# A change to a kernel

A Trainium2 kernel in Tile. Each change is traced through the code before it is run; then its result is given, and at the end why.

## The inputs

From the reference program:

~~~python
D_MODEL = 1024
BATCH = 1
SEQ = 256
DEPTH = 2
N_META = 16
D_MIX = D_MODEL
ATTN_WIDTH = D_MIX // 2
CONV_CH = D_MIX - ATTN_WIDTH
N_ATTN_HEADS = 4
V_HEAD_DIM = ATTN_WIDTH // N_ATTN_HEADS
HEAD_DIM = V_HEAD_DIM // 2
QK_WIDTH = N_ATTN_HEADS * 2 * HEAD_DIM
IN_WIDTH = 2 * QK_WIDTH + ATTN_WIDTH + 2 * CONV_CH
CONV_WIDTH = 31
D_FF = -(-8 * D_MODEL // (3 * 256)) * 256
ROPE_THETA = 10000.0
Q_BLOCK = 128
NORM_EPS = 1e-5
DEPTH_2 = 1
GDN_HEADS = 8
GDN_DK = 128
GDN_DV = 128
GDN_CONV = 4
GDN_CHUNK = 64
DIL_PATTERN = ((128, 1), (512, 4), (2048, 16))
DIL_HEADS_PER_GROUP = 4
DIL_HD = 128
DIL_BLOCK = 128
N_EXPERTS = 64
TOP_K = 8
N_GROUPS = 8
TOPK_GROUPS = 4
D_EXPERT = 256
D_SHARED = 256
ROUTE_SCALE = 2.5
MOE_TOKEN_BLOCK = 512
EPS = 1e-6
GDN_QK_W = GDN_HEADS * GDN_DK
GDN_V_W = GDN_HEADS * GDN_DV
N_DIL_GROUPS = len(DIL_PATTERN)
DIL_HEADS = N_DIL_GROUPS * DIL_HEADS_PER_GROUP
DIL_W = DIL_HEADS * DIL_HD
DIL_OUT_W = DIL_HEADS_PER_GROUP * DIL_HD
def setup_inputs(seed=0):
    out = dict(first_inputs(seed))
    for name, value in second_inputs(seed + 1).items():
        if name != "x":
            out[name + "_2"] = value
    return out
def setup_inputs(seed=0):
    import zlib
    import numpy as np
    out = dict(_drawn_inputs(seed))
    spreads = {}
    factors = {'gdn_norm_g_2': 3.454, 'dil_q_norm_g_2': 6.506, 'dil_k_norm_g_2': 4.086}
    for name, (base, spread) in spreads.items():
        noise = np.random.default_rng([zlib.crc32(name.encode()), seed]).standard_normal(out[name].shape)
        drawn = base * np.exp(spread * noise) if base else spread * noise
        out[name] = __import__('jax').numpy.asarray(drawn.astype(out[name].dtype))
    for name, factor in factors.items():
        out[name] = (out[name] * factor).astype(out[name].dtype)
    return out
~~~

## The kernel

This version passes the check below. Parts that the changes do not touch are left out, as marked.

~~~python
import math
from contextlib import ExitStack
import numpy as np
import concourse.bass as bass
import concourse.tile as tile
from concourse import mybir
from concourse._compat import with_exitstack
F32 = mybir.dt.float32
F32R = mybir.dt.float32r
I32 = mybir.dt.int32
AF = mybir.ActivationFunctionType
OP = mybir.AluOpType
NM, S, D = 16, 256, 1024
T = NM + S
QT = ((0, 16), (16, 128), (144, 128))
KC = D // 128
DFF = 2816
NF = DFF // 128
CW = 31
NEG = -1e30
PRI = 200
FIRST = 2000
LAM0 = [0.8 - 0.6 * math.exp(-0.3 * l) for l in range(2)]
EARLY = 1500
TAPS = ((0, 31),)
GQ, GK, GV, GZ, GB, DQ, DK, DV, GA, GBB = 0, 1024, 2048, 3072, 4096, 4112, 5648, 7184, 8720, 9744
BIG = 1e6
GROUPS = ((4, 64), (4, 64), (8, 32), (2, 128), (8, 32), (2, 128), (8, 32), (2, 128), (4, 64), (4, 64), (4, 64), (4, 64), (2, 128), (8, 32))
RANK = {128: 4, 64: 12, 32: 32}
CAP = np.array([64] * 4 + [128] * 8 + [64] * 20 + [32] * 32)
RING = ("xa",) * 3 + ("raw",) * 3 + ("hi",) * 3 + ("lo",) * 3 + ("xb",) * 3 + ("xc",)
SHG = 5
HG = 4
def blobs():
# ... lines 35 to 49 left out
    ang = np.tile(pos[None, :] * inv[:, None], (4, 1)).astype(f)
# ... lines 51 to 63 left out
    c3["tri8"] = np.tile((np.arange(8)[None, :] < np.arange(8)[:, None]).reshape(1, 64), (128, 1))
    c3["slot"] = np.tile(np.arange(128)[None, :] + 1 - BIG, (128, 1))
    e = np.arange(64)
    key = 63 - e + np.where(e < 4, (4 - e) * 1e5, 0)
    c3["key"] = np.tile(key[None, :], (128, 1))
# ... lines 69 to 78 left out
BLOBS = blobs()
def dap(src, off, dims):
    return bass.AP(tensor=src.tensor, offset=src.offset + off, ap=dims)
def body(tc, I, out, dbg=None, stages=("b1", "mix", "moe")):
    ctx = ExitStack()
    with ctx:
        K(ctx, tc, I, out, dbg or {}).run(stages)
class K:
    def __init__(s, ctx, tc, I, out, dbg):
        s.ctx, s.tc, s.nc, s.I, s.out, s.dbg = ctx, tc, tc.nc, I, out, dbg
# ... lines 89 to 91 left out
        s.V, s.A, s.PE, s.G, s.SP = nc.vector, nc.scalar, nc.tensor, nc.gpsimd, nc.sync
        s.cp = ctx.enter_context(tc.tile_pool(name="cp", bufs=1))
        s.wp = ctx.enter_context(tc.tile_pool(name="wp", bufs=1))
        s.hp = ctx.enter_context(tc.tile_pool(name="hp", bufs=1))
        s.bp_ = ctx.enter_context(ExitStack())
        s.bp = s.bp_.enter_context(tc.tile_pool(name="bp", bufs=1, reuse_waits="tile"))
        s.pp_ = ctx.enter_context(ExitStack())
        s.pp = s.pp_.enter_context(tc.tile_pool(name="pp", bufs=1, space=bass.MemoryType.PSUM))
    def big(s, i, dt=F32, shape=(6144,)):
        return s.bp.tile([128, *shape], dt, name="big" + "ab"[i])
    def mm(s):
        return s.pm() if s.late else s.pp.tile([128, 512], F32, name="mm", bufs=3)
    def ax(s):
        return s.pm() if s.late else s.pp.tile([128, 512], F32, name="ax", bufs=3)
    def dx(s):
        return s.pp.tile([128, 512], F32, name="dx", bufs=2)
    def consts(s, pool, i):
        arr, off = BLOBS[i]
        t = pool.tile([128, arr.shape[1]], F32, name=f"blob{i}")
        s.SP.dma_start(t, s.I[f"blob{i}"])
        return {k: t[:, o:o + n] for k, (o, n) in off.items()}
    def weights(s, src, r0, nk, c0, split=True, ld=None):
        with s.tc.high_priority(offset=PRI):
            ld = ld or src.ap[-2][0]
            raw = s.wp.tile([128, 8, 256], F32, name="raw", bufs=s.nraw)
            s.SP.dma_start(raw[:, :nk], dap(src, r0 * ld + c0, [[ld, 128], [128 * ld, nk], [1, 256]]))
            if not split:
                return raw
            hi = s.wp.tile([128, 8, 256], F32R, name="hi", bufs=s.nhi)
            lo = s.wp.tile([128, 8, 256], F32R, name="lo", bufs=s.nhi)
            h2 = (nk + 1) // 2
            for a, b in ((0, h2), (h2, nk)):
                s.A.copy(hi[:, a:b], raw[:, a:b])
                s.V.tensor_tensor(lo[:, a:b], raw[:, a:b], hi[:, a:b].bitcast(F32), op=OP.subtract)
            return hi, lo
    def mm3(s, ps, w, k, c, x, kx, t0, n, start, stop):
        a, b = w[0][:, k, c:c + 128], w[1][:, k, c:c + 128]
        xh, xl = x[0][:, kx, t0:t0 + n], x[1][:, kx, t0:t0 + n]
        s.PE.matmul(ps[:, :n], a, xh, start=start, stop=False)
        s.PE.matmul(ps[:, :n], a, xl, start=False, stop=False)
        s.PE.matmul(ps[:, :n], b, xh, start=False, stop=stop)
    def block2(s, wb, x, t0, n):
        ps = [s.mm(), s.mm()]
        tot, i = sum(nk for _, nk, _ in wb), 0
        for w, nk, k0 in wb:
            for k in range(nk):
                for p, c in zip(ps, (0, 128)):
                    s.mm3(p, w, k, c, x, k0 + k, t0, n, i == 0, i == tot - 1)
                i += 1
        return ps
    def tok2(s, w, x):
        ps = [s.mm(), s.mm()]
        for k in range(KC):
            for i, p in enumerate(ps):
                sl = slice(128 * i, 128 * i + 128)
                xh, xl = x[0][:, k, sl], x[1][:, k, sl]
                s.PE.matmul(p[:, :256], xh, w[0][:, k], start=(k == 0), stop=False)
                s.PE.matmul(p[:, :256], xh, w[1][:, k], start=False, stop=False)
                s.PE.matmul(p[:, :256], xl, w[0][:, k], start=False, stop=(k == KC - 1))
        return ps
    def rsqrt(s, out, in_, eps, scale):
        s.A.activation(out, in_, AF.Sqrt, bias=eps[:out.shape[0]], scale=scale)
        s.V.reciprocal(out, out)
    def columns(s, pool, to, names, eng, **kw):
        n = sum(r for _, r in names)
        pv = pool.tile([128, 128], F32, name="pv_" + names[0][0], **kw)
        po, o = {}, 0
        for nme, r in names:
            eng.dma_start(pv[o:o + r, :], dap(s.I[nme], 0, [[128, r], [1, 128]]))
            po[nme] = o
            o += r
        t = s.ax()
        s.PE.transpose(t[:, :n], pv[:n], s.C["ident"][:n, :n])
        pc = to.tile([128, n], F32, name="pc_" + names[0][0])
        s.V.tensor_copy(pc, t[:, :n])
        return {nme: pc[:, po[nme]:po[nme] + r] for nme, r in names}
    def run(s, stages):
        s.moe_next = "moe" in stages
        tc, cp, V = s.tc, s.cp, s.V
        with tc.high_priority(offset=FIRST):
            s.C = s.consts(cp, 0)
        s.eps5 = cp.tile([128, 1], F32, name="eps5")
        V.memset(s.eps5, 1e-5)
        s.eps6 = cp.tile([128, 1], F32, name="eps6")
        V.memset(s.eps6, 1e-6)
        if "b1" in stages:
            with tc.tile_pool(name="ap1", bufs=1) as s.ap:
                s.first_block()
        elif "mix" in stages:
            s.h = s.hp.tile([128, KC, T], F32, name="h", bufs=2)
# ... lines 182 to 184 left out
        if "mix" in stages:
            with tc.tile_pool(name="ap2", bufs=1, reuse_waits="tile") as s.ap:
                s.mixer()
        elif "moe" in stages:
            s.mod = cp.tile([128, 6, KC], F32, name="mod")
            s.SP.dma_start(s.mod, s.I["mod_in"])
            s.gf = cp.tile([128, KC], F32, name="gf")
            s.SP.dma_start(s.gf, s.I["gf_in"])
            s.xm = s.hp.tile([128, KC, T], F32, name="xm", tag="h", bufs=2)[:, :, :S]
            s.SP.dma_start(s.xm, s.I["xm_in"])
            with tc.tile_pool(name="ap2", bufs=1, reuse_waits="tile") as s.ap:
# ... lines 196 to 199 left out
        if "moe" in stages:
# ... lines 201 to 203 left out
            s.xp = s.ctx.enter_context(tc.tile_pool(name="xp", bufs=1, reuse_waits="tile"))
            s.pp = s.ctx.enter_context(tc.tile_pool(name="pq", bufs=1, space=bass.MemoryType.PSUM, reuse_waits="tile"))
            s.ap = s.ctx.enter_context(tc.tile_pool(name="ap3", bufs=1, reuse_waits="tile"))
            s.moe()
    def norm_in(s, h, g, t0, n):
        ap, A, V = s.ap, s.A, s.V
        xh = ap.tile([128, KC, T], F32R, name="xh")
        xl = ap.tile([128, KC, T], F32R, name="xl")
        ss = s.ax()
        sl = slice(t0, t0 + n)
        for k in range(KC):
# ... lines 215 to 217 left out
            sq = ap.tile([128, T], F32, name="sq", bufs=3)
            A.activation(sq[:, :n], h[:, k, sl], AF.Square)
            s.PE.matmul(ss[:, :n], s.C["ones"], sq[:, :n], start=(k == 0), stop=(k == KC - 1))
        r = ap.tile([128, T], F32, name="rstd", bufs=2)
        s.rsqrt(r[:, sl], ss[:, :n], s.eps5, 1.0 / D)
        return (xh, xl), r
    def first_params(s):
        I, V, A, PE, ap, ident = s.I, s.V, s.A, s.PE, s.ap, s.C["ident"]
        cwr = ap.tile([124, 2, 128], F32, name="cwr", tag="at", bufs=4)
        for l in range(2):
            s.G.dma_start(cwr[:, l, :], dap(I["conv_w"], l * CW * 512, [[128, 124], [1, 128]]))
        cw = ap.tile([128, 2, 124], F32, name="cw")
# ... lines 230 to 233 left out
        lamv = ap.tile([128, 4, 2, 64], F32, name="lamv", tag="vf", bufs=2)
        for i, nme in enumerate(("lam_q1", "lam_k1", "lam_q2", "lam_k2")):
            s.G.dma_start(lamv[:, i], dap(I[nme], 0, [[0, 128], [64, 2], [1, 64]]))
        lsum = ap.tile([128, 2, 2], F32, name="lsum")
        lscr = ap.tile([128, 64], F32, name="lscr")
# ... lines 239 to 243 left out
        nlam = ap.tile([128, 2], F32, name="nlam")
        V.tensor_tensor(nlam, lsum[:, 1], lsum[:, 0], op=OP.subtract)
        for l in range(2):
            V.tensor_scalar(nlam[:, l:l + 1], nlam[:, l:l + 1], -LAM0[l], None, op0=OP.add)
        return cw, nlam
    def first_block(s):
        nc, I, V, A, PE, SP, ap, cp = s.nc, s.I, s.V, s.A, s.PE, s.SP, s.ap, s.cp
        C, ident = dict(s.C), s.C["ident"]
        xin = s.big(0, F32, (2, D))
        xm = s.big(1, F32, (D,))[:NM]
        with s.tc.high_priority(offset=FIRST):
            for o in range(0, D, D // 2):
                SP.dma_start(xin[:, :, o:o + D // 2], dap(I["x"], o, [[D, 128], [128 * D, 2], [1, D // 2]]))
            SP.dma_start(xm, I["meta_tokens"])
            P = s.columns(ap, ap, (("norm1_g", 16),), SP, tag="scr", bufs=3)
        h = s.hp.tile([128, KC, T], F32, name="h", bufs=2)
        for k in range(KC):
            p = s.ax()
            ks = slice(k * 128, (k + 1) * 128)
            PE.transpose(p[:, 0:NM], xm[:, ks], ident[:NM, :NM])
            for i in range(2):
                PE.transpose(p[:, NM + i * 128:NM + (i + 1) * 128], xin[:, i, ks], ident)
            V.tensor_copy(h[:, k], p[:, :T])
        s.scr, s.row = dict(tag="scr", bufs=3), dict(tag="qraw", bufs=2)
        for l in range(2):
            w_in = I["w_in"][l]
            tq = NM if l else 0
            nq = T - tq
            x, r = s.norm_in(h, P["norm1_g"][:, 8 * l:8 * l + 8], 0, T)
            if l == 0:
                C.update(s.consts(ap, 1))
                P.update(s.columns(ap, ap, (("norm2_g", 16), ("b_glu", 16), ("conv_b", 8), ("conv_ln_g", 8), ("conv_ln_b", 8),
                                            ("subln_g", 2)), s.G, tag="scr", bufs=3))
                subg = ap.tile([128, 2], F32, name="subg")
                hbg = ap.tile([128, 2, 4], F32, name="hbg")
                hlg = ap.tile([128, 8], F32, name="hlg")
                hlb = ap.tile([128, 8], F32, name="hlb")
# ... lines 281 to 286 left out
                s.ada()
            s1 = s.big(0, F32, (NF * T,))
            s2 = s.big(1, F32, (NF * T,))
            def sub(t, o, a):
                return t[:, o:o + a * T].rearrange("p (a b) -> p a b", a=a)
            nz = 4 * (CW - 1 + T)
            z = s1[:, :nz].rearrange("p (a b) -> p a b", a=4)
            acc = sub(s1, nz, 4)
            cat = sub(s2, 0, KC)
            V.memset(z[:, :, :CW - 1], 0.0)
            for b in range(2):
# ... lines 298 to 301 left out
                for j in range(2):
                    c = 2 * b + j
                    a1 = ap.tile([128, T], F32, name="a1", bufs=2)
                    g1 = ap.tile([128, T], F32, name="g1", bufs=2)
                    V.tensor_tensor(a1, pa[j][:, :T], r, op=OP.mult)
                    V.tensor_tensor(g1, pg[j][:, :T], r, op=OP.mult)
                    A.activation(g1, g1, AF.Tanh, bias=hbg[:, l, c:c + 1], scale=0.5)
                    A.activation(a1, a1, AF.Identity, bias=P["b_glu"][:, 8 * l + c:8 * l + c + 1])
                    V.scalar_tensor_tensor(z[:, c, CW - 1:], g1, 1.0, a1, op0=OP.add, op1=OP.mult)
            crs, srs, mub = (s1[:, nz + i * T:nz + (i + 1) * T] for i in (12, 13, 14))
            V.tensor_tensor(crs, C["cos"], r, op=OP.mult)
            V.tensor_tensor(srs, C["sin"], r, op=OP.mult)
            qk = []
            for i, (t0, n) in enumerate(((tq, nq), (0, T))):
                dst = sub(s1, nz + (4 + 4 * i) * T, 4)
                qk.append(dst)
                sl = slice(t0, t0 + n)
                for b in range(2):
                    w = s.weights(w_in, 0, 8, 512 * i + 256 * b)
                    for j, p in enumerate(s.block2([(w, 8, 0)], x, t0, n)):
                        raw = ap.tile([128, T], F32, name="qraw", bufs=2)
# ... lines 323 to 331 left out
            for b in range(2):
                w = s.weights(w_in, 0, 8, 1024 + 256 * b)
                pvv = s.block2([(w, 8, 0)], x, 0, T)
                vf = ap.tile([128, 2, T], F32, name="vf", bufs=2)
# ... lines 336 to 342 left out
            for i, (q0, n) in enumerate(QT):
# ... lines 344 to 347 left out
                o_sb = ap.tile([128, 512], F32, name="osb", bufs=2)
                ss = ap.tile([128, 4], F32, name="oss", bufs=2)
                for hd in range(4):
                    st = ap.tile([128, 8], F32, name="st", bufs=8)
                    pr = ap.tile([128, 2, T], F32, name="pr", bufs=6)
# ... lines 353 to 368 left out
                    at = ap.tile([128, 3, 128], F32, name="at", bufs=4)
# ... lines 370 to 382 left out
                    scr = ap.tile([128, 128], F32, name="scr", bufs=3)
                    A.activation(scr[:n], po[:n, :128], AF.Square, accum_out=ss[:n, hd:hd + 1])
                rs = ap.tile([128, 4], F32, name="ors", bufs=2)
# ... lines 386 to 394 left out
            for c, n in s.taps:
                p = s.dx()
                for j in range(n):
                    dg = ap.tile([128, 128], F32, name="dg", bufs=4)
# ... lines 399 to 416 left out
            var = s.ax()
            A.activation(mub[:, :nq], mu[:, :nq], AF.Copy, scale=1.0 / 512)
            for c in range(4):
                V.tensor_tensor(acc[:, c, :nq], acc[:, c, :nq], mub[:, :nq], op=OP.subtract)
                sq = ap.tile([128, T], F32, name="sq", bufs=3)
                A.activation(sq[:, :nq], acc[:, c, :nq], AF.Square)
                PE.matmul(var[:, :nq], C["ones"], sq[:, :nq], start=(c == 0), stop=(c == 3))
            sd = ap.tile([128, T], F32, name="sd")
            s.rsqrt(sd[:, :nq], var[:, :nq], s.eps5, 1.0 / 512)
            for c in range(4):
                i = 4 * l + c
                V.tensor_tensor(acc[:, c, :nq], acc[:, c, :nq], sd[:, :nq], op=OP.mult)
                th = ap.tile([128, T], F32, name="sq", bufs=3)
                A.activation(th[:, :nq], acc[:, c, :nq], AF.Tanh, bias=hlb[:, i:i + 1], scale=hlg[:, i:i + 1])
                A.activation(acc[:, c, :nq], acc[:, c, :nq], AF.Identity, bias=P["conv_ln_b"][:, i:i + 1],
                             scale=P["conv_ln_g"][:, i:i + 1])
                V.scalar_tensor_tensor(acc[:, c, :nq], th[:, :nq], 1.0, acc[:, c, :nq], op0=OP.add, op1=OP.mult)
                V.tensor_scalar(cat[:, 4 + c, tq:], acc[:, c, :nq], 0.5, None, op0=OP.mult)
            h1 = s.hp.tile([128, KC, T], F32, name="h", bufs=2)
            for b in range(2):
# ... lines 437 to 444 left out
                for j in range(4):
                    V.tensor_tensor(h1[:, 4 * b + j, tq:], ps[j][:, :nq], h[:, 4 * b + j, tq:], op=OP.add)
            x, r = s.norm_in(h1, P["norm2_g"][:, 8 * l:8 * l + 8], tq, nq)
            fh = s.big(0, F32R, (NF, T))
            fl = s.big(1, F32R, (NF, T))
            for b in range(NF // 2):
# ... lines 451 to 454 left out
                for j in range(2):
                    f = 2 * b + j
                    g1 = ap.tile([128, T], F32, name="g1", bufs=2)
                    u1 = ap.tile([128, T], F32, name="a1", bufs=2)
# ... lines 459 to 462 left out
                    A.copy(fh[:, f, tq:], u1[:, :nq])
                    V.tensor_tensor(fl[:, f, tq:], u1[:, :nq], fh[:, f, tq:].bitcast(F32), op=OP.subtract)
            h = s.hp.tile([128, KC, T], F32, name="h", bufs=2)
            for b in range(4):
                ws = [(s.weights(I["w_down"][l], k0 * 128, nk, 256 * b), nk, k0) for k0, nk in ((0, 8), (8, 8), (16, 6))]
                for j, p in enumerate(s.block2(ws, (fh, fl), tq, nq)):
                    V.tensor_tensor(h[:, 2 * b + j, tq:], p[:, :nq], h1[:, 2 * b + j, tq:], op=OP.add)
        s.h = h
    def ada(s):
        I, V, A, ap = s.I, s.V, s.A, s.ap
        s.P2 = s.columns(ap, s.cp, (("b_ada_2", 48), ("c_2", 8), ("g_mix_2", 8), ("g_ffn_2", 8), ("final_g", 8),
                              ("gdn_norm_g_2", 1), ("dil_q_norm_g_2", 1), ("dil_k_norm_g_2", 1)), s.G, **s.scr)
        s.cs = s.cp.tile([128, KC], F32, name="cs")
        A.activation(s.cs, s.P2["c_2"], AF.Silu)
        s.sel = s.cp.tile([128, 1], F32, name="sel")
        V.memset(s.sel, 1.0 / 32)
        s.mod = s.cp.tile([128, 6, KC], F32, name="mod")
        s.nada = 0
    def ada_parts(s, n):
        V, A, PE, ap = s.V, s.A, s.PE, s.ap
        mod = s.mod.rearrange("p a b -> p (a b)")
        for i in range(s.nada, s.nada + n):
            w = s.weights(s.I["w_ada_2"][0], 0, 8, 256 * i, False)
            p = s.dx()
            for k in range(KC):
                q = 32 * (k % 4)
                PE.matmul(p[q:q + 32, :256], s.cs[:, k:k + 1].to_broadcast([128, 32]), w[:, k],
                          start=(k < 4), stop=(k >= 4))
            row = ap.tile([128, 256], F32, name="adarow", **s.row)
            A.copy(row, p[:, :256])
            for j in range(2):
                PE.matmul(p[:, 256 + j:257 + j], row[:, 128 * j:128 * j + 128], s.sel, start=True, stop=True)
            V.tensor_tensor(mod[:, 2 * i:2 * i + 2], p[:, 256:258], s.P2["b_ada_2"][:, 2 * i:2 * i + 2], op=OP.add)
        s.nada += n
    def mixer(s):
        nc, I, V, A, PE, SP, ap, cp = s.nc, s.I, s.V, s.A, s.PE, s.SP, s.ap, s.cp
        s.C2 = s.consts(ap, 2)
        C, C2, ident = s.C, s.C2, s.C["ident"]
        if not hasattr(s, "mod"):
            s.scr = s.row = dict(tag="sc", bufs=6)
            s.ada()
            s.ada_parts(24)
        P, mod, h = s.P2, s.mod, s.h
        w_in = I["w_in_2"][0]
        hs = slice(NM, T)
        gm = cp.tile([128, KC], F32, name="gm")
        V.scalar_tensor_tensor(gm, mod[:, 1], 1.0, P["g_mix_2"], op0=OP.add, op1=OP.mult)
        V.tensor_tensor(gm, gm, P["final_g"], op=OP.mult)
        gf = cp.tile([128, KC], F32, name="gf")
        V.scalar_tensor_tensor(gf, mod[:, 4], 1.0, P["g_ffn_2"], op0=OP.add, op1=OP.mult)
        s1, s2 = s.ax(), s.ax()
        for k in range(KC):
            a = ap.tile([128, S], F32, name="nsq", tag="sc", bufs=6)
            A.activation(a, h[:, k, hs], AF.Square)
            PE.matmul(s1[:, :S], C["ones"], a, start=(k == 0), stop=(k == KC - 1))
            b = ap.tile([128, S], F32, name="nsq", tag="sc", bufs=6)
            A.activation(b, h[:, k, hs], AF.Square, scale=P["final_g"][:, k:k + 1])
            PE.matmul(s2[:, :S], C["ones"], b, start=(k == 0), stop=(k == KC - 1))
        r1 = ap.tile([128, S], F32, name="r1", tag="Xp")
        s.rsqrt(r1, s1[:, :S], s.eps5, 1.0 / D)
        r2 = ap.tile([128, S], F32, name="r2", tag="Yp")
        V.tensor_tensor(r2, s2[:, :S], r1, op=OP.mult)
        V.tensor_tensor(r2, r2, r1, op=OP.mult)
        s.rsqrt(r2, r2, s.eps6, 1.0 / D)
        V.tensor_tensor(r2, r2, r1, op=OP.mult)
        xh = ap.tile([128, KC, S], F32R, name="hh")
        xl = ap.tile([128, KC, S], F32R, name="hl")
        x = (xh, xl)
        for k in range(KC):
            t = ap.tile([128, S], F32, name="nt", tag="sc", bufs=6)
            V.tensor_tensor(t, h[:, k, hs], r2, op=OP.mult)
            A.activation(xh[:, k], t, AF.Identity, bias=mod[:, 0, k:k + 1], scale=gm[:, k:k + 1])
            V.tensor_scalar(t, t, gm[:, k:k + 1], mod[:, 0, k:k + 1], op0=OP.mult, op1=OP.add)
            V.tensor_tensor(xl[:, k], t, xh[:, k].bitcast(F32), op=OP.subtract)
        x2 = s.hp.tile([128, KC, T], F32, name="x2", tag="h", bufs=2)[:, :, :S]
        for k in range(KC):
            V.scalar_tensor_tensor(x2[:, k], h[:, k, hs], P["final_g"][:, k:k + 1], r1, op0=OP.mult, op1=OP.mult)
        if "x2" in s.dbg:
            SP.dma_start(s.dbg["x2"], x2)
        ypre = s.hp.tile([128, KC, T], F32, name="ypre", tag="h", bufs=2)[:, :, :S]
        s.b0, s.b1 = s.big(0), s.big(1)
        s.gdn_scalars(x, w_in)
        ybf = ap.tile([128, 4, S], F32, name="ybf")
# ... lines 546 to 552 left out
        yb = (ap.tile([128, 4, S], F32R, name="ybh", tag="vb"), ap.tile([128, 4, S], F32R, name="ybl", tag="o_t"))
        A.copy(yb[0], ybf)
        V.tensor_tensor(yb[1], ybf, yb[0].bitcast(F32), op=OP.subtract)
        late = s.big(1, F32R, (3, 8, S))
        ya = (late[:, 0], late[:, 1])
        for b in range(4):
            w = s.weights(w_in, 0, 8, GZ + 256 * b)
            for j, p in enumerate(s.block2([(w, 8, 0)], x, 0, S)):
                hd = 2 * b + j
                z = ap.tile([128, S], F32, name="zs", tag="sc", bufs=6)
                A.activation(z, p[:, :S], AF.Silu)
                V.tensor_tensor(ypre[:, hd], ypre[:, hd], z, op=OP.mult)
                A.copy(ya[0][:, hd], ypre[:, hd])
                V.tensor_tensor(ya[1][:, hd], ypre[:, hd], ya[0][:, hd].bitcast(F32), op=OP.subtract)
        mh = late[:, 2]
        ml = ap.tile([128, KC, S], F32R, name="ml", tag="kvf")
        for b in range(4):
            sg = []
            for c0 in (GA, GBB):
                w = s.weights(w_in, 0, 8, c0 + 256 * b)
                for p in s.block2([(w, 8, 0)], x, 0, S):
                    g = ap.tile([128, S], F32, name="gate", tag="sc", bufs=6)
# ... lines 575 to 590 left out
        xm = s.hp.tile([128, KC, T], F32, name="xm", tag="h", bufs=2)[:, :, :S]
# ... lines 592 to 603 left out
    def gdn_scalars(s, x, w_in):
        I, V, A, PE, ap = s.I, s.V, s.A, s.PE, s.ap
        raw = ap.tile([128, KC, 16], F32, name="wba", tag="sc", bufs=6)
        hi = ap.tile([128, KC, 16], F32R, name="wbah", tag="sc", bufs=6)
        lo = ap.tile([128, KC, 16], F32R, name="wbal", tag="sc", bufs=6)
# ... lines 609 to 611 left out
        V.tensor_tensor(lo, raw, hi.bitcast(F32), op=OP.subtract)
# ... lines 613 to 616 left out
        ba = ap.tile([16, S], F32, name="ba_f", tag="sc", bufs=6)
# ... lines 618 to 622 left out
        par = ap.tile([128, 2, 8], F32, name="gpar")
        for i, n in enumerate(("gdn_a_log_2", "gdn_dt_bias_2")):
            s.G.dma_start(par[:, i], dap(I[n], 0, [[0, 128], [1, 8]]))
        def tl(n):
            return ap.tile([128, 2, 8], F32, name=n)
        beta, g, e, u = tl("beta"), tl("g"), tl("g_e"), tl("g_u")
        A.activation(beta, t3[:, :, 0:8], AF.Exp, scale=-1.0)
        V.tensor_scalar(beta, beta, 1.0, None, op0=OP.add)
# ... lines 631 to 634 left out
        V.tensor_scalar(g, g, 0.0, None, op0=OP.max)
        V.tensor_scalar(u, e, 1.0, None, op0=OP.add)
        V.scalar_tensor_tensor(e, u, -1.0, e, op0=OP.add, op1=OP.subtract)
        V.tensor_tensor(g, g, e, op=OP.subtract)
        A.activation(u, u, AF.Ln)
        V.tensor_tensor(g, g, u, op=OP.add)
# ... lines 641 to 652 left out
        cwr = ap.tile([96, 128], F32, name="gcwr", tag="sc", bufs=6)
# ... lines 654 to 656 left out
        s.gcw = ap.tile([128, 96], F32, name="gcw")
        V.tensor_copy(s.gcw, t[:, :96])
    def gdn(s, x, w_in, grp, ypre):
        nc, I, V, A, PE, ap = s.nc, s.I, s.V, s.A, s.PE, s.ap
        C, C2, ident = s.C, s.C2, s.C["ident"]
        h0 = grp * HG
        NU = 2 * HG
        hsl = slice(h0, h0 + HG)
        gs = s.gs
        def per(t, c):
            return t[:, c, hsl, None].to_broadcast([128, HG, 128])
        qkb = s.b1[:, :2048].rearrange("p (a b c d) -> p a b c d", a=HG, b=2, c=2)
        kvf = ap.tile([128, 2, HG, S], F32, name="kvf")
        kf, vf = kvf[:, 0], kvf[:, 1]
        rq = ap.tile([128, 2, HG], F32, name="rq", bufs=2)
        rk = ap.tile([128, 2, HG], F32, name="rk", bufs=2)
        pq = s.ax()
        for kind, c0 in enumerate((GK, GV, GQ)):
            for b in range(HG // 2):
                w = s.weights(w_in, 0, 8, c0 + 128 * h0 + 256 * b)
                for j, p in enumerate(s.block2([(w, 8, 0)], x, 0, S)):
                    hd = 2 * b + j
                    ct = (c0 // 128) + h0 + hd
                    acc = ap.tile([128, S], F32, name="cacc", tag="sc", bufs=6)
# ... lines 681 to 685 left out
                    if kind == 2:
                        A.activation(qkb[:, hd, :, 0, :], acc.rearrange("p (a b) -> p a b", a=2), AF.Silu)
                        sq = ap.tile([128, S], F32, name="nsq", tag="sc", bufs=6)
# ... lines 689 to 696 left out
        vb = ap.tile([128, 2, HG, 128], F32, name="vb")
        for c in range(2):
# ... lines 699 to 702 left out
            for hd in range(HG):
                scr = ap.tile([128, 128], F32, name="scr", bufs=3)
# ... lines 705 to 721 left out
        AQ = s.b1[:, 4096:].rearrange("p (a b c) -> p a b c", a=NU, b=2)
        for c in range(2):
            dt = ap.tile([128, HG, 128], F32, name="DT", tag="wT")
# ... lines 725 to 738 left out
        X = ap.tile([128, NU, 32], F32, name="Xp")
        Yp = ap.tile([128, NU, 32], F32, name="Yp")
        eye = C2["eye32"]
        def v3(p, n=32):
            return p[:, :NU * n].rearrange("p (a b) -> p a b", b=n)
        for lev in (1, 2, 4, 8, 16):
# ... lines 745 to 750 left out
            U = ap.tile([128, NU, 32], F32, name="Ulev", bufs=2)
# ... lines 752 to 762 left out
        inv = ap.tile([128, NU, 192], F32, name="inv", tag="kvf")
        G = s.G
# ... lines 765 to 770 left out
        U = ap.tile([128, NU, 32], F32, name="Ulev", bufs=2)
# ... lines 772 to 793 left out
        U2 = ap.tile([128, NU, 64], F32, name="U64", tag="u1")
# ... lines 795 to 800 left out
        def b3(p):
            return p.rearrange("p (a b) -> p a b", b=128)
        u1 = ap.tile([128, HG, 128], F32, name="u1")
# ... lines 804 to 807 left out
        st = ap.tile([128, HG, 128], F32, name="Sst")
# ... lines 809 to 812 left out
        o = ap.tile([128, 2, HG, 128], F32, name="o_t")
# ... lines 814 to 817 left out
        wT = ap.tile([128, HG, 128], F32, name="wT", tag="wT")
# ... lines 819 to 821 left out
        A.activation(wT, b3(p), AF.Copy, scale=-1.0)
# ... lines 823 to 826 left out
        vn = ap.tile([128, HG, 128], F32, name="vn", tag="u1")
# ... lines 828 to 838 left out
        so = ap.tile([128, 2, HG], F32, name="so", bufs=2)
        for c in range(2):
            for hd in range(HG):
                scr = ap.tile([128, 128], F32, name="scr", bufs=3)
                A.activation(scr, o[:, c, hd], AF.Square, scale=rq[:, c, hd:hd + 1], accum_out=so[:, c, hd:hd + 1])
        s.rsqrt(so, so, s.eps6, 1.0 / 128)
        V.tensor_tensor(so, so, rq, op=OP.mult)
# ... lines 846 to 851 left out
    def dilated(s, x, w_in, pair, yb):
        nc, I, V, A, PE, ap = s.nc, s.I, s.V, s.A, s.PE, s.ap
        C2, ident = s.C2, s.C["ident"]
        gg = ap.tile([128, 1], F32, name="dgg")
        V.tensor_scalar(gg, s.P2["dil_q_norm_g_2"], s.P2["dil_k_norm_g_2"], 128 ** -0.5, op0=OP.mult, op1=OP.mult)
        qf, kf, vt = (s.b0[:, 1536 * i:1536 * i + 1536].rearrange("p (a b c) -> p a b c", a=3, b=2) for i in range(3))
        for kind, (c0, dst) in enumerate(((DK, kf), (DQ, qf), (DV, None))):
            for g in range(3):
                w = s.weights(w_in, 0, 8, c0 + 512 * g + 256 * pair)
                for i, p in enumerate(s.tok2(w, x)):
# ... lines 862 to 864 left out
                    ss = ap.tile([128, 2], F32, name="dss", bufs=3)
                    tk = ap.tile([128, 2, 128], F32, name="dtk", bufs=2)
                    p3 = p[:, :256].rearrange("p (a b) -> p a b", a=2)
                    for j in range(2):
                        scr = ap.tile([128, 128], F32, name="dscr")
# ... lines 870 to 877 left out
        yt = ap.tile([128, 2, 2, 128], F32, name="dyt")
        for j in range(2):
            for i in range(2):
                nk = 128 * (i + 1)
                pr = s.b0[:, 4608 + 768 * i:5376 + 768 * i]
                st = ap.tile([128, 4], F32, name="dst", bufs=3)
# ... lines 884 to 901 left out
                pT = ap.tile([128, 768], F32, name="dpT", tag="dpT", bufs=1)
# ... lines 903 to 920 left out
    def score_begin(s):
        ap, PE = s.ap, s.PE
        s.C3 = s.consts(s.cp, 3)
        s.wr = [ap.tile([128, 4, 64], F32, name="wr", tag="sc", bufs=6) for _ in range(2)]
        for i, w in enumerate(s.wr):
            s.SP.dma_start(w, dap(s.I["w_router_2"], 512 * 64 * i, [[64, 128], [128 * 64, 4], [1, 64]]))
        s.rb = s.cp.tile([128, 64], F32, name="rb")
# ... lines 928 to 932 left out
        s.br = s.cp.tile([128, 64], F32, name="br")
        s.A.copy(s.br, p[:, :64])
        s.lg, s.sst, s.ss = (s.dx(), s.dx()), (s.ax(), s.ax()), s.ax()
    def score_tile(s, xm, k):
        ap, A, PE = s.ap, s.A, s.PE
        sq = ap.tile([128, S], F32, name="msq", tag="sc", bufs=6)
        A.activation(sq, xm[:, k], AF.Square)
        PE.matmul(s.ss[:, :S], s.C["ones"], sq, start=(k == 0), stop=(k == KC - 1))
        for i, p in enumerate(s.sst):
            PE.matmul(p[:, 0:1], sq[:, 128 * i:128 * i + 128], s.C["ones"][:, 0:1], start=(k == 0), stop=(k == KC - 1))
        xg = ap.tile([128, S], F32, name="xg", tag="sc", bufs=6)
        A.activation(xg, xm[:, k], AF.Copy, scale=s.gf[:, k:k + 1])
        for i, p in enumerate(s.lg):
            PE.matmul(p[:, :64], xg[:, 128 * i:128 * i + 128], s.wr[k // 4][:, k % 4], start=(k == 0),
                      stop=(k == KC - 1))
    def scores(s):
        V, A, PE = s.V, s.A, s.PE
        rt = s.cp.tile([128, 2], F32, name="rt")
        for i in range(2):
            A.activation(rt[:, i:i + 1], s.sst[i][:, 0:1], AF.Sqrt, bias=s.eps6, scale=1.0 / D)
        V.reciprocal(rt, rt)
        s.sc = s.cp.tile([128, 2, 64], F32, name="scores")
        for i in range(2):
            V.scalar_tensor_tensor(s.sc[:, i], s.lg[i][:, :64], rt[:, i:i + 1], s.br, op0=OP.mult, op1=OP.add)
        A.activation(s.sc, s.sc, AF.Exp, scale=-1.0)
    def score_end(s):
        ap, V, A, PE, mod = s.ap, s.V, s.A, s.PE, s.mod
        with s.tc.high_priority(offset=PRI):
            s.scores()
        r = ap.tile([128, S], F32, name="mr", tag="sc", bufs=6)
        s.rsqrt(r, s.ss[:, :S], s.eps6, 1.0 / D)
        s.h2 = s.hp.tile([128, KC, T], F32, name="h2", tag="h", bufs=2)[:, :, :S]
        for k in range(KC):
            t = ap.tile([128, S], F32, name="msq", tag="sc", bufs=6)
            V.tensor_tensor(t, s.xm[:, k], r, op=OP.mult)
            A.activation(s.h2[:, k], t, AF.Identity, bias=mod[:, 3, k:k + 1], scale=s.gf[:, k:k + 1])
    def pm(s):
        return s.pp.tile([128, 512], F32, name="pm", bufs=4)
    def accbank(s, i):
        return s.pp.tile([128, 512], F32, name=f"acc{i}")
    def early(s):
        s.nearly = getattr(s, "nearly", -1) + 1
        return s.accbank(s.nearly % 4)
    def moe(s):
        nc, I, V, A, PE, SP, ap, cp, tc = s.nc, s.I, s.V, s.A, s.PE, s.SP, s.ap, s.cp, s.tc
        C, C3, ident = s.C, s.C3, s.C["ident"]
        mod, xm = s.mod, s.xm
        h2, sc, rb = s.h2, s.sc, s.rb
        hth = ap.tile([128, 2, 8, 128], F32R, name="hth")
        htl = ap.tile([128, 2, 8, 128], F32R, name="htl")
# ... lines 983 to 993 left out
        with tc.high_priority(offset=EARLY):
            ws = s.load([0, 1]) + s.load([2, 3])
        with tc.high_priority(offset=PRI):
# ... lines 997 to 1001 left out
        at = dict(RANK)
# ... lines 1003 to 1016 left out
        for j in range(2):
            for i in range(2):
                js = slice(512 * j, 512 * j + 512)
                t = ap.tile([128, 512], F32, name="fin", tag="yh", bufs=2)
# ... lines 1021 to 1025 left out
    def residual(s):
        A, PE, ap, ident = s.A, s.PE, s.ap, s.C["ident"]
        xt = s.hp.tile([128, KC, T], F32, name="xt", tag="h", bufs=2)
        xt = xt.rearrange("p a b -> p (a b)")[:, :2 * D].rearrange("p (a b) -> p a b", a=2)
        gt2 = ap.tile([128, D], F32, name="gt2")
# ... lines 1031 to 1042 left out
    def route(s, sc, rb):
        V, PE, ap, C, C3 = s.V, s.PE, s.ap, s.C, s.C3
        V.tensor_scalar(sc, sc, 1.0, None, op0=OP.add)
        V.reciprocal(sc, sc)
        sel = ap.tile([128, 2, 8, 8], F32, name="sel")
        sel2 = sel.rearrange("p a b c -> p a (b c)")
        V.tensor_tensor(sel2, sc, rb[:, None, :].to_broadcast([128, 2, 64]), op=OP.add)
        srt = ap.tile([128, 2, 8, 8], F32, name="srt")
# ... lines 1051 to 1053 left out
        gsc = ap.tile([128, 2, 8], F32, name="gsc")
        V.tensor_tensor(gsc, srt[:, :, :, 0], srt[:, :, :, 1], op=OP.add)
        gt = ap.tile([128, 2, 8, 8], F32, name="gt")
        a = gsc[:, :, None, :].to_broadcast([128, 2, 8, 8])
        b = gsc[:, :, :, None].to_broadcast([128, 2, 8, 8])
        V.tensor_tensor(gt, a, b, op=OP.is_equal)
        V.tensor_tensor(gt.rearrange("p a b c -> p a (b c)"), gt.rearrange("p a b c -> p a (b c)"),
                        C3["tri8"][:, None, :].to_broadcast([128, 2, 64]), op=OP.mult)
        V.tensor_tensor(srt, a, b, op=OP.is_gt)
        V.tensor_tensor(gt, gt, srt, op=OP.add)
        V.tensor_reduce(gsc, gt, axis=mybir.AxisListType.X, op=OP.add)
        V.tensor_scalar(gsc, gsc, 3.5, None, op0=OP.is_lt)
        V.tensor_scalar(gsc, gsc, -1.0, -NEG, op0=OP.add, op1=OP.mult)
        V.tensor_tensor(sel, sel, gsc[:, :, :, None].to_broadcast([128, 2, 8, 8]), op=OP.add)
        m8 = ap.tile([128, 2, 8], F32, name="m8")
        rep = ap.tile([128, 2, 64], F32, name="rep")
# ... lines 1070 to 1072 left out
        M = ap.tile([128, 2, 64], F32, name="M")
        V.tensor_tensor(M, rep, sel2, op=OP.not_equal)
        cw = ap.tile([128, 2, 64], F32, name="cwt")
        V.tensor_tensor(cw, sc, M, op=OP.mult)
        sm = ap.tile([128, 2], F32, name="sm")
        V.tensor_reduce(sm, cw, axis=mybir.AxisListType.X, op=OP.add)
        V.reciprocal(sm, sm)
        V.tensor_scalar(sm, sm, 2.5, None, op0=OP.mult)
# ... lines 1081 to 1084 left out
    def places(s, M, n):
        V, PE, C = s.V, s.PE, s.C
        pos = s.ap.tile([128, 2, n], F32, name=f"pos{n}")
        for i in range(2):
            p = s.early()
            PE.matmul(p[:, :n], C["triu"], M[:, i, :n], start=True, stop=(i == 0))
            if i:
                PE.matmul(p[:, :n], C["ones"], M[:, 0, :n], start=False, stop=True)
            V.scalar_tensor_tensor(pos[:, i], M[:, i, :n], -BIG, p[:, :n], op0=OP.mult, op1=OP.add)
        return pos
    def order(s):
        V, A, PE, ap, C, C3, M = s.V, s.A, s.PE, s.ap, s.C, s.C3, s.M
# ... lines 1097 to 1101 left out
        s.st = st = ap.tile([64, 8], F32, name="ost")
        V.tensor_copy(st[:, 0:1], p[:64, 0:1])
        V.scalar_tensor_tensor(st[:, 1:2], p[:64, 0:1], 64.0, C3["keyc"][:64], op0=OP.mult, op1=OP.add)
        kr = ap.tile([64, 64], F32, name="okr")
        V.scalar_tensor_tensor(kr, q[:64, :64], 64.0, C3["key"][:64], op0=OP.mult, op1=OP.add)
        V.scalar_tensor_tensor(kr, kr, st[:, 1:2], C["ones"][:64, :64], op0=OP.is_gt, op1=OP.mult,
                               accum_out=st[:, 2:3])
        V.tensor_scalar(st[:, 2:3], st[:, 2:3], 1 - BIG, None, op0=OP.add)
        P = ap.tile([64, 64], F32, name="oP")
        V.tensor_scalar(P, C3["slot"][:64, :64], st[:, 2:3], None, op0=OP.is_equal)
        t = s.early()
        PE.matmul(t[:1, 0:64], C3["row"][:64], P, start=True, stop=True)
        s.ids = ap.tile([1, 64], I32, name="ids")
        V.tensor_copy(s.ids, t[:1, 0:64])
        Ms, s.cws = (ap.tile([128, 2, 64], F32, name=n) for n in ("Ms", "cws"))
        for src, dst in ((M, Ms), (s.cw, s.cws)):
# ... lines 1118 to 1120 left out
            sT = ap.tile([64, 256], F32, name="osT", tag="sil", bufs=2)
# ... lines 1122 to 1127 left out
        s.P = P
    def wtile(s, tag):
        pool, n = {"xa": (s.xp, 3), "xb": (s.xp, 3), "xc": (s.ap, 1)}.get(tag, (s.wp, 3))
        return pool.tile([128, 2048], F32, name="we", tag=tag, bufs=n)
    def load(s, es, ring=RING):
        I, SP = s.I, s.SP
# ... lines 1134 to 1149 left out
    def shared(s, h2, wsg, wsu, wsd):
        V, A, PE, ap = s.V, s.A, s.PE, s.ap
        sg = ap.tile([128, 2, S], F32, name="shg")
# ... lines 1153 to 1168 left out
    def group(s, pos, cw, ws, c, first=False, last=False):
        V, A, PE, ap = s.V, s.A, s.PE, s.ap
        ident = s.C["ident"]
        n, ne = 256 // c, 128 // c
        oh = ap.tile([128, 2, n, c], F32R, name="oh", tag="oh", bufs=2)
# ... lines 1174 to 1176 left out
        xT = ap.tile([128, 8, 256], F32, name="xT")
# ... lines 1178 to 1185 left out
        for ps in range(2):
# ... lines 1187 to 1195 left out
            ohT = ap.tile([128, 256], F32R, name="ohT", bufs=2)
            A.copy(ohT, p[:, :256])
            cs = ap.tile([128, 1], F32, name="cs", bufs=2)
# ... lines 1199 to 1207 left out
            sil = ap.tile([128, 256], F32, name="sil", bufs=2)
            A.activation(sil, gu[:, :256], AF.Silu)
            hp = ap.tile([128, 2, 128], F32, name="hp", bufs=2)
# ... lines 1211 to 1215 left out
            hT = ap.tile([128, 2, 128], F32, name="hT", bufs=2)
            A.copy(hT, p[:, :256].rearrange("p (a b) -> p a b", a=2))
            beg, fin = first and ps == 0, last and ps == 1
            for j in range(2):
# ... lines 1220 to 1224 left out
                yh = ap.tile([128, 512], F32R, name="yh", bufs=2)
                yl = ap.tile([128, 512], F32R, name="yl", bufs=2)
# ... lines 1227 to 1232 left out
    def further(s):
        V, A, PE, ap, C3, C, st = s.V, s.A, s.PE, s.ap, s.C3, s.C, s.st
# ... lines 1235 to 1245 left out
        s.left = ap.tile([1, 1], I32, name="left")
# ... lines 1247 to 1249 left out
        it = ap.tile([64, 2, 64], F32, name="fit")
# ... lines 1251 to 1259 left out
        s.fe = ap.tile([128, 3, 64], F32, name="fe")
        V.tensor_copy(s.fe, p[:, :192].rearrange("p (a b) -> p a b", a=3))
        V.tensor_scalar(s.fe[:, 1], s.fe[:, 1], 1 - BIG, None, op0=OP.add)
    def pick(s, r, move, po, co):
        V, ap = s.V, s.ap
        eq = ap.tile([128, 64], F32, name="peq", bufs=2)
        V.tensor_scalar(eq, s.C3["slot"][:, :64], r, None, op0=OP.is_equal)
        scr = ap.tile([128, 64], F32, name="pscr", bufs=2)
        for i in range(2):
            V.scalar_tensor_tensor(scr, eq, 1.0, s.pos[:, i], op0=OP.mult, op1=OP.mult, accum_out=po[:, i])
            V.scalar_tensor_tensor(scr, eq, 1.0, s.cws[:, i], op0=OP.mult, op1=OP.mult, accum_out=co[:, i])
        V.tensor_scalar(po, po, move, None, op0=OP.subtract)
    def overflow(s, res, gt2):
        nc, V, A, PE, ap, tc, SP, I = s.nc, s.V, s.A, s.PE, s.ap, s.tc, s.SP, s.I
        ident = s.C["ident"]
        cnt = ap.tile([128, 1], F32, name="vcnt")
        V.memset(cnt, 1 - BIG)
        n = nc.values_load(s.left[0:1, 0:1], min_val=0, max_val=64)
        with tc.For_i(0, n, 1):
            oneh = ap.tile([128, 64], F32, name="voneh")
            V.tensor_scalar(oneh, s.C3["slot"][:, :64], cnt, None, op0=OP.is_equal)
            V.tensor_scalar(cnt, cnt, 1.0, None, op0=OP.add)
            ev = ap.tile([128, 3], F32, name="vev")
            scr = ap.tile([128, 64], F32, name="vscr")
            for i in range(3):
                V.scalar_tensor_tensor(scr, oneh, 1.0, s.fe[:, i], op0=OP.mult, op1=OP.mult, accum_out=ev[:, i:i + 1])
            ei = ap.tile([1, 1], I32, name="vei")
            V.tensor_copy(ei, ev[:1, 0:1])
            rv = SP.value_load(ei[0:1, 0:1], min_val=0, max_val=63)
            po = ap.tile([128, 2, 1], F32, name="vpo")
            co = ap.tile([128, 2, 1], F32, name="vco")
            s.pick(ev[:, 1:2], ev[:, 2:3], po, co)
            w = s.load([rv], ("raw",))[0]
            oh = ap.tile([128, 2, 64], F32, name="voh", tag="oh", bufs=2)
            V.tensor_tensor(oh, po.to_broadcast([128, 2, 64]), s.C3["slot"][:, None, :64].to_broadcast([128, 2, 64]),
                            op=OP.is_equal)
# ... lines 1296 to 1301 left out
            xT = ap.tile([128, 8, 64], F32, name="vxT", tag="xT")
# ... lines 1303 to 1308 left out
            ohT = ap.tile([64, 256], F32, name="vohT", tag="ohT", bufs=2)
            A.copy(ohT, p[:64, :256])
            cs = ap.tile([64, 1], F32, name="vcs")
# ... lines 1312 to 1316 left out
            sil = ap.tile([64, 256], F32, name="vsil", tag="sil", bufs=2)
            A.activation(sil, gu[:64, :256], AF.Silu)
            hp = ap.tile([64, 2, 128], F32, name="vhp", tag="hp", bufs=2)
# ... lines 1320 to 1324 left out
            hT = ap.tile([128, 2, 64], F32, name="vhT", tag="hT", bufs=2)
            A.copy(hT, p[:, :128].rearrange("p (a b) -> p a b", a=2))
            for j in range(2):
# ... lines 1328 to 1331 left out
                y = ap.tile([64, 512], F32, name="vy", tag="yl", bufs=2)
                A.copy(y, py[:64])
                for i in range(2):
                    p = s.pm()
                    PE.matmul(p, ohT[:, 128 * i:128 * i + 128], y, start=True, stop=True)
                    t = ap.tile([128, 512], F32, name="fin", tag="yh", bufs=2)
                    V.tensor_tensor(t, p, gt2[:, js], op=OP.mult)
                    V.tensor_tensor(res[:, i, js], t, res[:, i, js], op=OP.add)
_INS = ["x", "meta_tokens", "norm1_g", "w_in", "b_glu", "conv_w", "conv_b", "conv_ln_g", "conv_ln_b", "lam_q1", "lam_k1",
# ... lines 1341 to 1344 left out
def kernel(**inputs):
# ... lines 1346 to 1350 left out
    aps = {n: nc.dram_tensor(f"in_{n}", a.shape, mybir.dt.from_np(a.dtype), kind="ExternalInput").ap()
           for n, a in arrays.items()}
    out = nc.dram_tensor("out_0", (1, S, D), F32, kind="ExternalOutput").ap()
# ... lines 1354 to 1358 left out
~~~

## The check

Each version is built for the chip and then run in the instruction-level simulator with its race detector on. The run must end, and the outputs must be finite and agree with the reference within bounds. A version can fail by a data race, a semaphore race, a deadlock, NaN or inf, wrong values, a read of memory that it has not written, or a refusal by the build. The simulator fills memory that was never written with NaN and refuses most reads of bytes that still belong to an earlier tile. Tile gives a tile its slot at its first write; tiles of one tag take their slots in the order in which the code first writes them, while other ready work may be reordered; a deadlock over slots is found when the kernel is built.

## Change 1, to the kernel above

~~~diff
--- before.py
+++ after.py
@@ -265,6 +265,7 @@
                 PE.transpose(p[:, NM + i * 128:NM + (i + 1) * 128], xin[:, i, ks], ident)
             V.tensor_copy(h[:, k], p[:, :T])
         s.scr, s.row = dict(tag="scr", bufs=3), dict(tag="qraw", bufs=2)
+        s.nsq = dict(tag="sq", bufs=3)
         for l in range(2):
             w_in = I["w_in"][l]
             tq = NM if l else 0
@@ -463,11 +464,15 @@
                     A.copy(fh[:, f, tq:], u1[:, :nq])
                     V.tensor_tensor(fl[:, f, tq:], u1[:, :nq], fh[:, f, tq:].bitcast(F32), op=OP.subtract)
             h = s.hp.tile([128, KC, T], F32, name="h", bufs=2)
+            if l:
+                s.mix_begin()
             for b in range(4):
                 ws = [(s.weights(I["w_down"][l], k0 * 128, nk, 256 * b), nk, k0) for k0, nk in ((0, 8), (8, 8), (16, 6))]
                 for j, p in enumerate(s.block2(ws, (fh, fl), tq, nq)):
                     V.tensor_tensor(h[:, 2 * b + j, tq:], p[:, :nq], h1[:, 2 * b + j, tq:], op=OP.add)
-        s.h = h
+                    if l:
+                        s.mix_tile(h, h1, 2 * b + j)
+        s.h, s.hg = h, h1
     def ada(s):
         I, V, A, ap = s.I, s.V, s.A, s.ap
         s.P2 = s.columns(ap, s.cp, (("b_ada_2", 48), ("c_2", 8), ("g_mix_2", 8), ("g_ffn_2", 8), ("final_g", 8),
@@ -494,47 +499,57 @@
                 PE.matmul(p[:, 256 + j:257 + j], row[:, 128 * j:128 * j + 128], s.sel, start=True, stop=True)
             V.tensor_tensor(mod[:, 2 * i:2 * i + 2], p[:, 256:258], s.P2["b_ada_2"][:, 2 * i:2 * i + 2], op=OP.add)
         s.nada += n
+    def mix_begin(s):
+        P, V, cp = s.P2, s.V, s.cp
+        s.gm = cp.tile([128, KC], F32, name="gm")
+        V.scalar_tensor_tensor(s.gm, s.mod[:, 1], 1.0, P["g_mix_2"], op0=OP.add, op1=OP.mult)
+        V.tensor_tensor(s.gm, s.gm, P["final_g"], op=OP.mult)
+        s.msum = (s.ax(), s.ax())
+    def mix_tile(s, h, hg, k):
+        A, PE, hs = s.A, s.PE, slice(NM, T)
+        for p, g in zip(s.msum, (1.0, s.P2["final_g"][:, k:k + 1])):
+            a = s.ap.tile([128, S], F32, name="nsq", **s.nsq)
+            A.activation(a, h[:, k, hs], AF.Square, scale=g)
+            PE.matmul(p[:, :S], s.C["ones"], a, start=(k == 0), stop=(k == KC - 1))
+        A.activation(hg[:, k, hs], h[:, k, hs], AF.Copy, scale=s.gm[:, k:k + 1])
     def mixer(s):
         nc, I, V, A, PE, SP, ap, cp = s.nc, s.I, s.V, s.A, s.PE, s.SP, s.ap, s.cp
         s.C2 = s.consts(ap, 2)
         C, C2, ident = s.C, s.C2, s.C["ident"]
         if not hasattr(s, "mod"):
-            s.scr = s.row = dict(tag="sc", bufs=6)
+            s.scr = s.row = s.nsq = dict(tag="sc", bufs=6)
             s.ada()
             s.ada_parts(24)
+            s.mix_begin()
+            s.hg = s.hp.tile([128, KC, T], F32, name="hg", tag="h", bufs=2)
+            for k in range(KC):
+                s.mix_tile(s.h, s.hg, k)
         P, mod, h = s.P2, s.mod, s.h
         w_in = I["w_in_2"][0]
         hs = slice(NM, T)
-        gm = cp.tile([128, KC], F32, name="gm")
-        V.scalar_tensor_tensor(gm, mod[:, 1], 1.0, P["g_mix_2"], op0=OP.add, op1=OP.mult)
-        V.tensor_tensor(gm, gm, P["final_g"], op=OP.mult)
         gf = cp.tile([128, KC], F32, name="gf")
         V.scalar_tensor_tensor(gf, mod[:, 4], 1.0, P["g_ffn_2"], op0=OP.add, op1=OP.mult)
-        s1, s2 = s.ax(), s.ax()
-        for k in range(KC):
-            a = ap.tile([128, S], F32, name="nsq", tag="sc", bufs=6)
-            A.activation(a, h[:, k, hs], AF.Square)
-            PE.matmul(s1[:, :S], C["ones"], a, start=(k == 0), stop=(k == KC - 1))
-            b = ap.tile([128, S], F32, name="nsq", tag="sc", bufs=6)
-            A.activation(b, h[:, k, hs], AF.Square, scale=P["final_g"][:, k:k + 1])
-            PE.matmul(s2[:, :S], C["ones"], b, start=(k == 0), stop=(k == KC - 1))
-        r1 = ap.tile([128, S], F32, name="r1", tag="Xp")
-        s.rsqrt(r1, s1[:, :S], s.eps5, 1.0 / D)
-        r2 = ap.tile([128, S], F32, name="r2", tag="Yp")
-        V.tensor_tensor(r2, s2[:, :S], r1, op=OP.mult)
-        V.tensor_tensor(r2, r2, r1, op=OP.mult)
-        s.rsqrt(r2, r2, s.eps6, 1.0 / D)
-        V.tensor_tensor(r2, r2, r1, op=OP.mult)
+        s1, s2 = s.msum
+        with s.tc.high_priority(offset=PRI):
+            m1 = ap.tile([128, S], F32, name="m1", tag="Yp")
+            A.activation(m1, s1[:, :S], AF.Identity, bias=s.eps5, scale=1.0 / D)
+            r2 = ap.tile([128, S], F32, name="r2", tag="Xp")
+            V.tensor_scalar(r2, m1, 1e-6, None, op0=OP.mult)
+            V.scalar_tensor_tensor(r2, s2[:, :S], 1.0 / D, r2, op0=OP.mult, op1=OP.add)
+            A.activation(r2, r2, AF.Sqrt)
+            V.reciprocal(r2, r2)
         xh = ap.tile([128, KC, S], F32R, name="hh")
         xl = ap.tile([128, KC, S], F32R, name="hl")
         x = (xh, xl)
         for k in range(KC):
             t = ap.tile([128, S], F32, name="nt", tag="sc", bufs=6)
-            V.tensor_tensor(t, h[:, k, hs], r2, op=OP.mult)
-            A.activation(xh[:, k], t, AF.Identity, bias=mod[:, 0, k:k + 1], scale=gm[:, k:k + 1])
-            V.tensor_scalar(t, t, gm[:, k:k + 1], mod[:, 0, k:k + 1], op0=OP.mult, op1=OP.add)
-            V.tensor_tensor(xl[:, k], t, xh[:, k].bitcast(F32), op=OP.subtract)
-        x2 = s.hp.tile([128, KC, T], F32, name="x2", tag="h", bufs=2)[:, :, :S]
+            V.tensor_tensor(t, s.hg[:, k, hs], r2, op=OP.mult)
+            A.activation(xh[:, k], t, AF.Identity, bias=mod[:, 0, k:k + 1])
+            V.scalar_tensor_tensor(xl[:, k], t, mod[:, 0, k:k + 1], xh[:, k].bitcast(F32), op0=OP.add, op1=OP.subtract)
+        r1 = ap.tile([128, S], F32, name="r1", tag="Yp")
+        A.activation(r1, m1, AF.Sqrt)
+        V.reciprocal(r1, r1)
+        x2 = h[:, :, hs]
         for k in range(KC):
             V.scalar_tensor_tensor(x2[:, k], h[:, k, hs], P["final_g"][:, k:k + 1], r1, op0=OP.mult, op1=OP.mult)
         if "x2" in s.dbg:
~~~

### Trace

1. Hunks in diff order.
 - `s.nsq = dict(tag="sq", bufs=3)`: scratch tag for the new squares, in pool `ap1`.
 - Down-projection of the first block: `mix_begin()` before the `b` loop when `l` is 1, `mix_tile(h, h1, 2 * b + j)` after each residual add, and `s.h, s.hg = h, h1`. Touches `h`, `h1` and two `ax` banks.
 - New `mix_begin` and `mix_tile`: write `s.gm`, accumulate `s.msum`, overwrite `hg[:, k, hs]`.
 - `mixer`, branch without `mod`: `s.nsq` on tag `sc`, plus `mix_begin`, an `hg` tile on tag `h`, and eight `mix_tile` calls.
 - `mixer`, norm: the sums come from `s.msum`; `m1` on tag `Yp`, `r2` on tag `Xp`, later `r1` on tag `Yp`.
 - `mixer`, operands: `t` from `s.hg`, `xl` by one scalar_tensor_tensor, and `x2 = h[:, :, hs]` in place of its own tile.

2. Does the scratch name mix shapes badly? `nsq` is [128, 256] F32 on tag `sq`, whose other tiles are `ap.tile([128, T], F32, name="sq", bufs=3)`, 272 columns. A tag takes the largest tile, so the slot holds it. Per trip the tile is written by Square and read by one matmul, which frees it; with three slots nothing waits on itself.

3. Are the PSUM banks enough? `ax` has `bufs=3`. `s.msum = (s.ax(), s.ax())` takes two for the whole down-projection and into the mixer. The projection uses `block2`, which takes `mm`, also three banks. Total is 3 + 3 + 2 `dx` = 8 banks, unchanged. The two sums sit in different tiles, hence different banks, so `start=(k == 0)` on one does not clear the other's bits; the Trainium skill's PSUM page says a first matmul clears the written bits of its whole bank, and only that bank. At k = 0 both start, at k = 3 both add, at k = 7 both stop. Both are read in the mixer after the stop. The pool `pp` outlives `ap1`, so the tiles survive the pool change.

4. Is `h1` safe to overwrite as `hg`? At k = 0 (`b` 0, `j` 0): the add reads `h1[:, 0, tq:]` with `tq` = 16 and writes `h[:, 0, 16:]`; then `A.activation(hg[:, 0, hs], h[:, 0, hs], AF.Copy, ...)` writes `h1[:, 0, 16:272]`. The add precedes it in program order and Tile adds the wait. At k = 5 and k = 7 the pattern is the same, each on its own index. The other reader, `s.norm_in(h1, ...)`, comes earlier in the code. No later read wants the old `h1`. This closes on Tile's tracked write-after-read dependency.

5. Who writes `gm`'s inputs? `s.mod[:, 1]` covers flat columns 8 to 15, written by `ada_parts` for i = 4 to 7. The calls to `ada_parts` in the first block are in left-out lines, so whether these parts precede `mix_begin` is not visible. `s.P2` and `s.mod` themselves exist, since `s.ada()` is called at `l == 0`.

6. Are the new operands legal? In `zip(s.msum, (1.0, s.P2["final_g"][:, k:k + 1]))` the scale is an immediate or a [128, 1] SBUF operand; ScalarE takes either. `scalar_tensor_tensor(r2, s2[:, :S], 1.0 / D, r2, ...)` has one PSUM input and one SBUF input, within the limit of one PSUM tensor input. `A.activation(m1, s1[:, :S], AF.Identity, bias=s.eps5, ...)` has a bias written in `run`.

7. Does the algebra hold? Let m1 = s1/D + 1e-5. The old factor was r1/sqrt(s2·r1²/D + 1e-6) with r1 = 1/sqrt(m1). Multiplying through gives 1/sqrt(s2/D + 1e-6·m1), which is the new `r2`. `hg` already holds h·gm, so t = h·gm·r2 and `xh` adds mod 0; `xl` is (t + mod 0) − xh. The values agree with the old form.

8. Is `x2` in place safe? `V.scalar_tensor_tensor(x2[:, k], h[:, k, hs], ...)` reads and writes the same elements at each k. The squares and the `hg` copies of that `h` come earlier in the code, and `xh` is now built from `hg`. The next tiles on tag `h` (`ypre`, then `xm`) have two slots: `ypre` can follow `hg`, whose last read is the `t` loop, while `h` keeps holding x2. No circular need appears in the printed lines here.

9. Which slots do `m1`, `r2` and `r1` take? `ap2` is opened with `bufs=1`, and none of these three calls gives `bufs`. Tag `Xp` has one slot: `r2` takes it and is only rewritten in place, so it is one tile. Tag `Yp` has one slot too: `m1 = ap.tile([128, S], F32, name="m1", tag="Yp")` takes it at the Identity activation. The old code had r1 on `Xp` and r2 on `Yp`, one tile per tag, so no sharing between them existed.

10. What does the second `Yp` tile need? `r1 = ap.tile([128, S], F32, name="r1", tag="Yp")` is a new tile, and its first write is `A.activation(r1, m1, AF.Sqrt)`. To start, that instruction needs the only `Yp` slot. The slot is freed by the release of `m1`, and a release depends on every accessor of the tile. The accessors of `m1` are the Identity write, the read in `V.tensor_scalar(r2, m1, 1e-6, ...)`, and this same Sqrt, which reads it.

11. Could anything break that circle? Could `r1` be treated as an in-place rewrite of `m1`? It is a separate `tile()` object, while an in-place rewrite would name `m1` as the output, as `A.activation(r2, r2, AF.Sqrt)` does for `r2`. Could a second slot exist? The pool default is 1, and the later `Yp` in `gdn`, `ap.tile([128, NU, 32], F32, name="Yp")`, gives no `bufs` either; the printed `Xp` is likewise single. Does `reuse_waits="tile"` help? Its name concerns waits on reuse; it cannot free a tile before its last reader, and that last reader is the instruction asking for the slot. Reordering does not help, because the dependence lies inside one instruction.

12. What follows? The Sqrt into `r1` waits for the release of `m1`, and that release waits for the Sqrt. The x2 loop, which reads `r1`, and everything after it stay blocked. Such a cycle over slots is found while the kernel is built, before any simulated value exists.

13. Weighing: banks, overwrite of `h1`, operands, algebra and the in-place `x2` close; the placing of `ada_parts` is unseen and would only matter at simulation. The `Yp` circle is certain on every schedule and is met at the build. The forecast is a deadlock over the single `Yp` slot, between `m1` and `r1`.

Verdict before the run: it deadlocks (chance of passing: 3 in 100).

### Result

The version deadlocked.

~~~text
DeadlockException: Deadlock detected!
Tile r1_7720 (needed by I-7721, InstActivation from kernel.py::550) is waiting for a slot of tag 'Yp' of pool 'ap2' (bufs=1); all of that tag's slots are held by m1_7679.
Tile kvf_9643 (needed by I-9710, InstActivation from kernel.py::709) is waiting for a slot of tag 'kvf' (without tag= or offset=, a tile's tag is its name) of pool 'ap2' (bufs=1); all of that tag's slots are held by inv_8676.
Tile cacc_9915 (needed by I-9916, InstActivation from kernel.py::696) is waiting for a slot of tag 'sc' of pool 'ap2' (bufs=6); all of that tag's slots are held by cacc_9705, cacc_9711, cacc_9775, cacc_9781, cacc_9845, cacc_9851.
Tile mm_9936 (needed by I-9940, InstMatmult from kernel.py::130) is waiting for a slot of tag 'mm' (without tag= or offset=, a tile's tag is its name) of pool 'pp' (bufs=3); all of that tag's slots are held by mm_9865, mm_9866, mm_9935.
Tile hi_10769 (needed by I-10771, InstTensorCopy from kernel.py::124) is waiting for a slot of tag 'hi' (without tag= or offset=, a tile's tag is its name) of pool 'wp' (bufs=3); all of that tag's slots are held by hi_10007, hi_10685, hi_9929.
Tile raw_11019 (needed by I-11020, InstDMACopy from kernel.py::117) is waiting for a slot of tag 'raw' (without tag= or offset=, a tile's tag is its name) of pool 'wp' (bufs=3); all of that tag's slots are held by raw_10767, raw_10851, raw_10935.
If the tiles on a line above must be live at the same time, raise bufs= for their tag or give some of them another tag.
  line 1369, in kernel: with tile.TileContext(nc, schedule_with_timeline_sim=True) as tc:
~~~

## Trying a fix

Steps 9 to 12 found this: r1_7720, needed by I-7721 at line 550, waits for the only slot of 'Yp' in 'ap2', held by m1_7679, which that Sqrt reads. Rewriting m1 in place removes the second tile without needing more memory.

~~~diff
--- before.py
+++ after.py
@@ -547,5 +547,5 @@
             A.activation(xh[:, k], t, AF.Identity, bias=mod[:, 0, k:k + 1])
             V.scalar_tensor_tensor(xl[:, k], t, mod[:, 0, k:k + 1], xh[:, k].bitcast(F32), op0=OP.add, op1=OP.subtract)
-        r1 = ap.tile([128, S], F32, name="r1", tag="Yp")
+        r1 = m1
         A.activation(r1, m1, AF.Sqrt)
         V.reciprocal(r1, r1)
~~~

With `r1 = m1`, Sqrt and reciprocal rewrite the tile that already owns `Yp`. The read of `m1` for `r2` comes earlier and is tracked, and the x2 loop is the last printed reader, after which `gdn` can take `Yp`. No slot or byte is added. What remains is what the deadlock hid: the unseen `ada_parts` calls, left-out readers of the reused tiles, and rounding of the regrouped norm. These weigh little. Chance of passing: 93 in 100.

The patched version passed the check.

The pass confirms that rewriting `m1` in place ends the deadlock, and that the version as a whole agrees with the reference in the simulator; the patched version was not run on a chip. The patch cures the fault and keeps the change's early sums, its `hg` operands and `x2` in place. It gives up only the separate `r1` tile. No run tested any single hunk alone. The printed lines show no other place to mend.

## Why change 1 failed

The deciding rule is Tile's: a tile gets its slot at its first write, and a slot comes free only after every accessor of the tile in it. The rule is applied to the printed pool and tag, and the message confirms it. In the passing kernel `r1` stood on `Xp` and `r2` on `Yp`, one tile per tag, so neither asked for a slot that the other held.

On a chip. The build stops while the instructions are being ordered, so no program exists and nothing reaches a chip.

The trace in hindsight. The trace's forecast was right, by the real cause. Step 10 decided it, and step 11 closed the ways out; its remark on `reuse_waits="tile"` was a reading of the name, and the message agrees with it.

Step 12 is false where it says that everything after the x2 loop stays blocked. The message shows `inv_8676`, which `gdn` creates after that loop, already holding the `kvf` slot, and later `cacc`, `mm`, `hi` and `raw` tiles holding theirs. Work that did not need `r1` or the `Yp` slot went on until other slots ran out. The cycle itself does not depend on that remark.

Step 5 left open whether `ada_parts` has written `mod[:, 1]` before `mix_begin`; those calls are in left-out lines. The deadlock does not settle it, but the patched version keeps the same `mix_begin` and agreed with the reference. That pass also supports steps 3, 4, 7 and 8 in the simulator.

To carry over. When an edit moves tiles between tags, ask for each tag whose slots are all held whether every tile in them still has a use that is, or must come after, the first write of the new tile. If so, none of those slots can be released and the build finds a deadlock. With one slot, a first write that reads the tile holding it is enough.
